# A change to a kernel

A Trainium2 kernel in raw Bass. Each change is traced through the code before it is run; then its result is given, and at the end why.

## The inputs

From the reference program:

~~~python
D_MODEL = 1024
BATCH = 1
SEQ = 1024
DEPTH = 1
DEC_BATCH = 8
DEC_SEQ = 8
PAST_LEN = 8192
PAGE_SIZE = 128
EPS = 1e-6
MIX_WIDTH = D_MODEL
POOL_WIDTH = MIX_WIDTH // 2
POOL_WINDOWS = (2, 4, 8, 16)
POOL_GROUPS = len(POOL_WINDOWS)
POOL_GROUP = POOL_WIDTH // POOL_GROUPS
POOL_MAX_WIN = max(POOL_WINDOWS)
GLA_HEADS = 4
GLA_V_WIDTH = MIX_WIDTH - POOL_WIDTH
GLA_QK_WIDTH = GLA_V_WIDTH // 2
GLA_DK = GLA_QK_WIDTH // GLA_HEADS
GLA_DV = GLA_V_WIDTH // GLA_HEADS
GLA_LOWRANK = 16
GLA_GATE_NORM = 16.0
GLA_CHUNK = 32
IN_WIDTH = POOL_WIDTH + 2 * GLA_QK_WIDTH + 2 * GLA_V_WIDTH + GLA_LOWRANK
N_EXPERT_GROUPS = 4
EXPERTS_PER_GROUP = 4
N_EXPERTS = N_EXPERT_GROUPS * EXPERTS_PER_GROUP
EXPERT_TOP_K = 2
D_EXPERT = D_MODEL // 2
kernel_name = "hymba_pool_gla_hiermoe_step"
_drawn_inputs = setup_inputs
def setup_inputs(seed: int = 0) -> dict:
    key = jax.random.key(seed)
    ks = jax.random.split(key, 24)
    f32 = jnp.float32
    def nrm(k, shape, scale):
        return jax.random.normal(k, shape, f32) * scale
    return {
        "x_prompt": nrm(ks[0], (BATCH, SEQ, D_MODEL), 1.0),
        "x_sample": nrm(ks[1], (DEC_BATCH, DEC_SEQ, D_MODEL), 1.0),
        "state_pool": nrm(ks[2], (DEPTH, DEC_BATCH, POOL_MAX_WIN - 1, POOL_WIDTH), 1.0),
        "state_gla": nrm(ks[3], (DEPTH, DEC_BATCH, GLA_HEADS, GLA_DK, GLA_DV), 0.5),
        "norm1_g": 1.0 + nrm(ks[4], (DEPTH, D_MODEL), 0.05),
        "w_in": nrm(ks[5], (DEPTH, D_MODEL, IN_WIDTH), D_MODEL ** -0.5),
        "w_gk2": nrm(ks[6], (DEPTH, GLA_LOWRANK, GLA_QK_WIDTH), GLA_LOWRANK ** -0.5),
        "b_gk": nrm(ks[7], (DEPTH, GLA_QK_WIDTH), 0.1),
        "w_pool": nrm(ks[8], (DEPTH, POOL_GROUPS, POOL_GROUP, POOL_GROUP), POOL_GROUP ** -0.5),
        "pool_scale": 1.0 + nrm(ks[9], (DEPTH, POOL_WIDTH), 0.1),
        "gla_norm_g": 1.0 + nrm(ks[10], (DEPTH, GLA_DV), 0.05),
        "w_out": nrm(ks[11], (DEPTH, MIX_WIDTH, D_MODEL), MIX_WIDTH ** -0.5),
        "norm2_g": 1.0 + nrm(ks[12], (DEPTH, D_MODEL), 0.05),
        "w_router_group": nrm(ks[13], (DEPTH, D_MODEL, N_EXPERT_GROUPS), D_MODEL ** -0.5),
        "b_router_group": nrm(ks[14], (DEPTH, N_EXPERT_GROUPS), 0.01),
        "w_router_expert": nrm(ks[15], (DEPTH, D_MODEL, N_EXPERTS), D_MODEL ** -0.5),
        "b_router_expert": nrm(ks[16], (DEPTH, N_EXPERTS), 0.01),
        "w_gate": nrm(ks[17], (DEPTH, N_EXPERTS, D_MODEL, D_EXPERT), D_MODEL ** -0.5),
        "w_up": nrm(ks[18], (DEPTH, N_EXPERTS, D_MODEL, D_EXPERT), D_MODEL ** -0.5),
        "w_down": nrm(ks[19], (DEPTH, N_EXPERTS, D_EXPERT, D_MODEL), D_EXPERT ** -0.5),
        "final_g": 1.0 + nrm(ks[20], (D_MODEL,), 0.05),
    }
def setup_inputs(seed=0):
    import zlib
    import numpy as np
    out = dict(_drawn_inputs(seed))
    spreads = {}
    factors = {'b_router_group': 3.231, 'b_router_expert': 7.606}
    for name, (base, spread) in spreads.items():
        noise = np.random.default_rng([zlib.crc32(name.encode()), seed]).standard_normal(out[name].shape)
        drawn = base * np.exp(spread * noise) if base else spread * noise
        out[name] = __import__('jax').numpy.asarray(drawn.astype(out[name].dtype))
    for name, factor in factors.items():
        out[name] = (out[name] * factor).astype(out[name].dtype)
    return out
~~~

## The kernel

This version passes the check below. Parts that the changes do not touch are left out, as marked.

~~~python
from contextlib import ExitStack
import concourse.bass as bass
from concourse import mybir
from concourse.alu_op_type import AluOpType as ALU
F32 = mybir.dt.float32
F32R = mybir.dt.float32r
BF16 = mybir.dt.bfloat16
I32 = mybir.dt.int32
ACT = mybir.ActivationFunctionType
AX = mybir.AxisListType
P = 128
D = 1024
KC = D // P
SEQ = 1024
DEC_B, DEC_T = 8, 8
NS = DEC_B * DEC_T
N = SEQ + NS
TT = 9
# ... lines 19 to 21 left out
PG = 4
# ... lines 23 to 27 left out
U_W = U_S + DEC_B * SEG
HEADS = 4
DK, DV = 64, 128
LR = 16
NG, NE = 4, 16
# ... lines 33 to 36 left out
SB = 32
W = 160
W2 = W - P
assert 4 * W2 == P
PARTS = 6
# ... lines 42 to 47 stand in the diff
    w_out = A["w_out"].rearrange("l (k p) n -> p (l k) n", p=P)
    x_rows = [A["x_prompt"][0, i * P:(i + 1) * P, :] for i in range(TT - 1)]
    x_rows.append(A["x_sample"].rearrange("a t d -> (a t) d"))
    h2_dram = nc.dram_tensor("h2_rows", [N, D], F32).ap()
    sums_dram = nc.dram_tensor("sums", [N, D], F32).ap()
    with ExitStack() as whole:
        def sb(name, shape, dt=F32, ctx=whole):
            return ctx.enter_context(nc.sbuf_tensor(name, shape, dt))
        def sem(name):
            return whole.enter_context(nc.semaphore(name))
        bank = [whole.enter_context(nc.psum_tensor(f"bank{i}", [P, 512], F32)) for i in range(8)]
        ident = sb("ident", [P, P])
        onesf = sb("onesf", [P, P])
        eps_c = sb("eps_c", [P, 1])
        rank_m = sb("rank_m", [P, NE * TT])
        table = sb("table", [P, NE, TT, PARTS], BF16)
        iota_w = sb("iota_w", [P, 2 * P])
        steps = sb("steps", [1, 2], I32)
        once = sb("once", [P, 1])
        x1 = sb("x1", [P, TT, D])
        with ExitStack() as before_uT:
            halves = sb("halves", [P, 11 * 1024], F32R, ctx=before_uT)
        uT = sb("uT", [P, PG, U_W])
        gT = sb("gT", [P, HEADS, N])
# ... lines 72 to 91 stand in the diff
    v = sb("v", [P, TT, 512], ctx=c1)
    lr_or_decay = sb("lr_or_decay", [P, N], ctx=c1)
    lrT = lr_or_decay
    X_AT = (0, 1, 2, 5, 6)
# ... lines 96 to 183 left out
    def v_tokens(n, half):
        at = 8192 + (2048, 0, 1024)[n % 3] + 512 * half
# ... lines 186 to 236 left out
    GC = 17
    @blk.sync
    def _(sp):
# ... lines 240 to 267 left out
        last = [index[("k", 1, 2)], index[("q", 1, 2)], index[("v", 0, 8)], index[("v", 0, 8)],
# ... lines 269 to 285 left out
    def _(pe):
# ... lines 287 to 296 left out
        def group(kind, m, b):
# ... lines 298 to 318 left out
            elif kind == "q":
                tn = BLK[b][1]
                for k in range(KC):
                    pe.wait_ge(s_ql, KC * (b + 1) + k + 1)
                    whi, wlo = [q_weights(k, half)[:, m * P:(m + 1) * P] for half in range(2)]
# ... lines 324 to 636 left out
    def _(dve):
        chain = [0]
        def link(ins):
            chain[0] += 1
            ins.then_inc(s_d, 1)
            dve.wait_ge(s_d, chain[0])
# ... lines 643 to 756 left out
        def decayed_q(c):
# ... lines 758 to 762 left out
            for a in range(2):
                rows = slice(64 * a, 64 * a + 64)
# ... lines 765 to 782 left out
        def state(c):
            dve.wait_ge(s_o, c + 1)
            for h in range(HEADS):
                p, a = h // 2, 64 * (h % 2)
                add = bank[3][a:a + 64, p * 256 + 2 * a:p * 256 + 2 * a + DV]
# ... lines 788 to 794 left out
        def out_norm(c):
            n = ROWS[c]
            dve.wait_ge(s_rs, c + 1)
            O_, R_ = bank[2][:, :], rs
            dst = v[:, c, :] if c < TT - 1 else R_
            dst = dst.rearrange("p (h t) -> p h t", h=HEADS)[:, :, 0:n]
# ... lines 801 to 874 left out
        def state_add(b):
            dve.wait_ge(s_ku, b + 1)
            for a in range(2):
                src = bank[[0, 3][b % 2]][64 * a:64 * a + 64, :].rearrange("p (q x) -> p q x", q=2)[
# ... lines 879 to 902 left out
        nc.vector.tensor_tensor(gT[:, :, SEQ:N], gT[:, :, SEQ:N], rs.rearrange("p (h t) -> p h t", t=P)[:, :, 0:NS],
                                ALU.mult)
        for b in range(4, DEC_B):
            state_add(b)
# ... lines 907 to 916 stand in the diff
    h2T = sb("h2T", [P, 2, KC, P], ctx=c2)
    g2b = sb("g2b", [P, D], ctx=c2)
    rb = sb("rb", [P, NG + NE], ctx=c2)
    ssq = sb("ssq2", [P, TT], ctx=c2)
    root = sb("root2", [P, TT], ctx=c2)
    rstd = sb("rstd2", [P, TT], ctx=c2)
    L = sb("L", [P, TT, NG + NE], ctx=c2)
# ... lines 924 to 951 stand in the diff
    rlim = sb("rlim", [P, 8], ctx=c2)
    r_c = sem("r_c")
# ... lines 954 to 960 stand in the diff
    r_xout = sem("r_xout")
    r_ah, r_al = sem("r_ah"), sem("r_al")
    r_gc, r_d, r_ex, r_exd, r_m, r_rk, r_hf = [sem(x) for x in ("r_gc", "r_d", "r_ex", "r_exd", "r_m", "r_rk", "r_hf")]
# ... lines 964 to 973 stand in the diff
        nc.gpsimd.memset(rlim[:], 0.0).then_inc(r_gc, 1)
        nc.gpsimd.iota(first[:], [[-1, 4]], base=4, channel_multiplier=0,
                       allow_small_or_imprecise_dtypes=True).then_inc(r_gc, 1)
        nc.gpsimd.iota(table[:, :, :, 0], [[0, NE], [1, TT]], base=1, channel_multiplier=0,
                       allow_small_or_imprecise_dtypes=True).then_inc(r_gc, 1)
        nc.gpsimd.iota(iota_w[:, 0:P], [[1, P]], base=0, channel_multiplier=0,
                       allow_small_or_imprecise_dtypes=True).then_inc(r_gc, 1)
        nc.gpsimd.iota(iota_w[:, P:], [[0, P // W2], [1, W2]], base=P, channel_multiplier=0,
# ... lines 982 to 989 stand in the diff
                       allow_small_or_imprecise_dtypes=True).then_inc(r_gc, 1)
        nc.gpsimd.memset(later[:, :, 0:1], 0.0).then_inc(r_fl, 1)
        nc.gpsimd.memset(later[:, :, 3:4], 1.0).then_inc(r_fl, 1)
        pool.wait_ge(r_exd, 2)
        nc.gpsimd.tensor_tensor(both[:], oh1[:], oh2[:], ALU.add).then_inc(r_fl, 1)
        pool.wait_ge(r_fl, 3)
        nc.gpsimd.tensor_copy(later[:, :, 1:2], both[:, :, 0:1]).then_inc(r_fl, 1)
        nc.gpsimd.tensor_tensor(later[:, :, 2:3], both[:, :, 0:1], both[:, :, 1:2], ALU.add).then_inc(r_fl, 1)
# ... lines 998 to 1003 stand in the diff
        sp.wait_ge(r_wz, 1)
        with nc.allow_non_contiguous_dma(reason="router weights, 16 and 64 bytes a row"):
            sp.dma_start(wr[:, :, 0:NG], A["w_router_group"][0].rearrange("(k p) n -> p k n", p=P)).then_inc(r_c, 16)
            sp.dma_start(wr[:, :, NG:NG + NE], A["w_router_expert"][0].rearrange("(k p) n -> p k n", p=P)).then_inc(r_c, 16)
        sp.dma_start(rb[:, 0:NG], A["b_router_group"].broadcast_to([P, NG])).then_inc(r_c, 16)
        sp.dma_start(rb[:, NG:], A["b_router_expert"].broadcast_to([P, NE])).then_inc(r_c, 16)
        for i in range(TT):
            sp.dma_start(x1[0:ROWS[i], i, :], x_rows[i]).then_inc(r_xt[i], 16)
# ... lines 1012 to 1016 left out
        for u in (4, 5):
            dst, src = expert_unit(A, ring, wdn, u, 0)
            sp.dma_start(dst, src).then_inc(e_w[u], 16)
        sp.wait_ge(r_wl, 2 * KC)
        for u in range(4):
            dst, src = expert_unit(A, ring, wdn, u, 0)
# ... lines 1023 to 1032 left out
    def _(pe):
# ... lines 1034 to 1084 left out
            if h == 1 and i >= 1:
                router(i - 1)
        router(TT - 1)
        logits(TT - 2)
# ... lines 1089 to 1098 stand in the diff
            r = ROWS[i]
            if i >= 2:
                act.wait_ge(r_st, i - 1)
# ... lines 1102 to 1147 left out
    def _(dve):
        chain = [0]
        def link(ins):
            chain[0] += 1
            ins.then_inc(r_d, 1)
            dve.wait_ge(r_d, chain[0])
        def logit_out(i):
            r = ROWS[i]
            dve.wait_ge(r_lg, i + 1)
            nc.vector.tensor_tensor(L[0:r, i, :], bank[7][0:r, 0:NG + NE], rb[0:r, :], ALU.add).then_inc(r_lgev, 1)
        def strips_out(i):
            r = ROWS[i]
            dve.wait_ge(r_st, i + 1)
# ... lines 1161 to 1169 stand in the diff
            nc.vector.tensor_tensor(alo[:, n % 2, 0:4, 0:r], uT[:, :, t0:t0 + r],
                                    ahi[:, n % 2, 0:4, 0:r].bitcast(F32), ALU.subtract)
            nc.vector.tensor_tensor(alo[:, n % 2, 4:8, 0:r], gT[:, :, t0:t0 + r],
                                    ahi[:, n % 2, 4:8, 0:r].bitcast(F32), ALU.subtract).then_inc(r_al, 1)
        def weights_lo(h):
            for k in range(KC):
                dve.wait_ge(r_wh, KC * h + k + 1)
                nc.vector.tensor_tensor(wlo[:, k, :].rearrange("p (u n) -> p u n", u=2),
                                        ring[:, 2 * h:2 * h + 2, k, :],
                                        whi[:, k, :].bitcast(F32).rearrange("p (u n) -> p u n", u=2),
                                        ALU.subtract).then_inc(r_wl, 1)
        def residual(n):
            h, i = n // TT, n % TT
            r = ROWS[i]
            dve.wait_ge(r_xt[i], 16)
            dve.wait_ge(r_y, n + 1)
            nc.vector.tensor_tensor(x1[0:r, i, h * 512:(h + 1) * 512], x1[0:r, i, h * 512:(h + 1) * 512],
# ... lines 1187 to 1192 stand in the diff
                residual(n - 1)
        weights_lo(1)
        residual(TT - 1)
        for i in range(TT):
# ... lines 1197 to 1216 left out
        def b(ap, shape):
            return ap.unsqueeze(2).broadcast_to(shape)
# ... lines 1219 to 1226 left out
        nc.vector.tensor_tensor(t4[:], gl, b(s1[:], [P, TT, NG]), ALU.subtract).then_inc(r_exd, 1)
        link(nc.vector.tensor_tensor(pr[:], el.rearrange("p t (g j) -> p t g j", g=NG),
                                     ohg[:].unsqueeze(3).broadcast_to([P, TT, NG, 4]), ALU.mult))
        link(nc.vector.tensor_reduce(es[:], pr[:].rearrange("p t g j -> p t j g"), axis=AX.X, op=ALU.add))
        pick(oh1, es[:], s1)
        link(nc.vector.scalar_tensor_tensor(out=es[:], in0=oh1[:], scalar=-3e38, in1=es[:], op0=ALU.mult, op1=ALU.add))
# ... lines 1233 to 1271 stand in the diff
    block.close()
    c2.close()
def expert_unit(A, ring, wdn, u, e):
    if u < 4:
        w = (A["w_gate"], A["w_up"])[u % 2].rearrange("l e (k p) n -> (l e) p k n", p=P)
# ... lines 1277 to 1289 stand in the diff
    base = sb("base", [P, 2], ctx=c3)
    skip = sb("skip", [P, 2], ctx=c3)
    below = sb("below", [P, 2], ctx=c3)
    to = sb("to", [P, 4, 2], ctx=c3)
    lists = sb("lists", [P, 4, 2], I32, ctx=c3)
    lists_next = sb("lists_next", [P, 4, 2], I32, ctx=c3)
    lists_now = sb("lists_now", [P, 4, 2], I32, ctx=c3)
    weight = sb("weight", [P, 2], ctx=c3)
    weight_next = sb("weight_next", [P, 2], ctx=c3)
    weight_now = sb("weight_now", [P, 2], ctx=c3)
    sg = sb("sg", [P, 2, W], ctx=c3)
# ... lines 1301 to 1307 stand in the diff
    z2 = sb("z2", [P, CW], ctx=c3)
    ot2 = sb("ot2", [P, CW], ctx=c3)
    squares2 = sb("squares2", [P, CW], ctx=c3)
    ssq = sb("ssq3", [P, 4], ctx=c3)
    root = sb("root3", [P, 2], ctx=c3)
    rstd = sb("rstd3", [P, 2], ctx=c3)
# ... lines 1314 to 1328 stand in the diff
    e_old, e_z, e_sq, e_sql, e_s0 = sem("e_old"), sem("e_z"), sem("e_sq"), sem("e_sql"), sem("e_s0")
    e_ms, e_rt, e_rs, e_ot = sem("e_ms"), sem("e_rt"), sem("e_rs"), sem("e_ot")
    e_sum, e_out, e_fin = sem("e_sum"), sem("e_out"), sem("e_fin")
    block = ExitStack()
# ... lines 1333 to 1335 left out
    def last_step(eng):
        return eng.value_load(steps[0:1, 1:2], min_val=NE - 1, max_val=NE * ROUNDS - 1)
    @blk.sync
    def _(sp):
# ... lines 1340 to 1345 left out
        with sp.Fori(0, n - 1) as i:
            e = (i + 1) % NE
            for u in range(6):
# ... lines 1349 to 1351 left out
                    sp.wait_ge(e_yl, i + 1)
                    sp.wait_ge(e_wl, i * 4 + 4)
                dst, src = expert_unit(A, ring, wdn, u, bass.ds(e, 1))
# ... lines 1355 to 1375 stand in the diff
                    oob_is_err=False).then_inc(signal, 16)
        def send_results(signal):
            send(2, y_prompt, SEQ, ot, ot2[:], signal)
            send(3, y_sample, NS, ot, ot2[:], signal)
        def hold():
            nc.gpsimd.tensor_tensor(hold_at[:], ident[:, 0:1], ident[:, 1:2], ALU.add).then_inc(e_hold, 1)
# ... lines 1382 to 1392 stand in the diff
        rows_x()
        pool.wait_ge(e_hold, 3)
        pool.wait_ge(e_next, 2)
# ... lines 1396 to 1424 left out
        send_results(e_fin)
        pool.wait_ge(e_fin, 64)
        pool.wait_ge(e_xg, n * 16 + 16)
# ... lines 1428 to 1434 stand in the diff
                                         facts[:, t, :], start=t == 0, stop=t == TT - 1)
            x.then_inc(e_ix, 1)
        def rows_in(left):
# ... lines 1438 to 1455 left out
        def down(h, k):
            hi, lo = hs[:, k, 0, :], hs[:, k, 1, :]
            whi, wlo = [w[:, k, h * 512:(h + 1) * 512] for w in (wdhi, wdlo)]
# ... lines 1459 to 1463 left out
        def left_down():
            for k in range(4):
                for j in range(4):
                    at = (k % 2) * D + j * CW
# ... lines 1468 to 1473 left out
        def step(i, first, last):
            pe.wait_ge(e_xe, i * 3 + 3)
            for f in range(4):
                pe.wait_ge(e_h, i * 4 + (1 if f < 2 else f))
                if f % 2 == 0:
                    pe.wait_ge(e_w[f], i * 16 + 16)
                    pe.wait_ge(e_w[f + 1], i * 16 + 16)
# ... lines 1481 to 1494 stand in the diff
            left_down()
            for h in range(2):
                for k in range(4):
                    if h == 0:
                        pe.wait_ge(e_wl, i * 4 + k + 1)
                        pe.wait_ge(e_hl, i * 4 + k + 1)
# ... lines 1501 to 1515 stand in the diff
        pe.wait_ge(e_sql, n)
# ... lines 1517 to 1523 stand in the diff
                nc.scalar.activation(sg[:, f % 2, :], bank[f % 2][:, 0:W], ACT.Silu).then_inc(e_si, 1)
                for k in ((0,), (1,), (2, 3), ())[f]:
                    if k % 2 == 0:
                        act.wait_ge(e_w[4 + k // 2], i * 16 + 16)
                    nc.scalar.copy(wdhi[:, k, :], wdn[:, k // 2, (k % 2) * D:(k % 2 + 1) * D]).then_inc(e_wh, 1)
                act.wait_ge(e_h, i * 4 + f + 2)
                nc.scalar.copy(hs[:, f, 0, :], hid[:, f, 0:P]).then_inc(e_hh, 1)
# ... lines 1531 to 1533 left out
            for h in range(2):
                act.wait_ge(e_z, i * 3 + h + 3)
                nc.scalar.activation(squares[:, h * 512:(h + 1) * 512], z[:, h * 512:(h + 1) * 512], ACT.Square,
                                     scale=D ** -0.5, accum_out=ssq[:, h:h + 1]).then_inc(e_sq, 1)
# ... lines 1538 to 1540 left out
            act.wait_ge(e_ms, i + 1)
            nc.scalar.activation(root[:, 1:2], bank[6][:, 2 * P:2 * P + 1], ACT.Sqrt, bias=eps_c[:]).then_inc(e_rt, 1)
    @blk.vector
# ... lines 1544 to 1550 stand in the diff
            nc.vector.tensor_scalar(rank_m[:, bass.ds(e * TT, TT)], rank_m[:, bass.ds(e * TT, TT)], float(-W), None,
                                    ALU.add).then_inc(e_rk, 1)
        def indices(s):
            sums = bank[7][:, 0:2 * PARTS].rearrange("p (c f) -> p c f", c=2)
            nc.vector.tensor_scalar(far[:], sums[:, :, 0], 0.0, FAR, ALU.is_equal, ALU.mult)
            nc.vector.tensor_reduce(weight[:], sums[:, :, 2:5], axis=AX.X, op=ALU.add)
            nc.vector.tensor_scalar(skip[:], sums[:, :, 5], once[:], None, ALU.mult)
            nc.vector.tensor_scalar(tok[:], sums[:, :, 0], float(P), None, ALU.mult).then_inc(e_far, 1)
            dve.wait_ge(e_far, s * 6 + 1)
            nc.vector.tensor_tensor(tok[:], tok[:], sums[:, :, 1], ALU.add).then_inc(e_far, 1)
            dve.wait_ge(e_far, s * 6 + 2)
            nc.vector.scalar_tensor_tensor(out=base[:], in0=tok[:], scalar=float(-P), in1=far[:], op0=ALU.add,
                                           op1=ALU.add)
            nc.vector.tensor_scalar(to[:, 0, :], tok[:], float(-P), 0.0, ALU.add, ALU.max).then_inc(e_far, 1)
            dve.wait_ge(e_far, s * 6 + 3)
            nc.vector.scalar_tensor_tensor(out=to[:, 2, :], in0=base[:], scalar=once[:], in1=skip[:], op0=ALU.add,
                                           op1=ALU.subtract).then_inc(e_far, 1)
            nc.vector.tensor_tensor(to[:, 1, :], base[:], skip[:], ALU.add)
            dve.wait_ge(e_far, s * 6 + 4)
            nc.vector.tensor_scalar(below[:], to[:, 2, :], float(SEQ), 4 * FAR, ALU.is_lt, ALU.mult).then_inc(e_far, 1)
            dve.wait_ge(e_far, s * 6 + 5)
            nc.vector.scalar_tensor_tensor(out=to[:, 3, :], in0=to[:, 2, :], scalar=float(-SEQ), in1=below[:],
                                           op0=ALU.add, op1=ALU.add).then_inc(e_far, 1)
            dve.wait_ge(e_far, s * 6 + 6)
            nc.vector.tensor_copy(lists[:, :, 0], to[:, :, 0])
            nc.vector.scalar_tensor_tensor(out=lists[:, :, 1], in0=to[:, :, 1], scalar=4.0,
                                           in1=chunk[:].broadcast_to([P, 4]), op0=ALU.mult,
                                           op1=ALU.add).then_inc(e_idx, 1)
# ... lines 1579 to 1597 stand in the diff
                nc.vector.tensor_copy(xT[:, 4 * h:4 * h + 4, 0:P],
                                      bank[4 + h][:, :].rearrange("p (k t) -> p k t", t=P)).then_inc(e_xe, 1)
            dve.wait_ge(e_xt, base + 3)
            nc.vector.tensor_copy(xT[:, :, P:W].rearrange("p (j h) t -> p h j t", h=2),
                                  bank[6][:, 0:KC * W2].rearrange("p (h j t) -> p h j t", h=2, t=W2)
                                  ).then_inc(e_xe, 1)
        def gated_lo(i, f):
            dve.wait_ge(e_hh, i * 4 + f + 1)
            nc.vector.tensor_tensor(hs[:, f, 1, :], hid[:, f, 0:P], hs[:, f, 0, :].bitcast(F32),
                                    ALU.subtract).then_inc(e_hl, 1)
        def weights_lo(i, k):
# ... lines 1609 to 1636 stand in the diff
            if not last:
                x_out(i * 3 + 3)
            dve.wait_ge(e_free, i + 1)
            dve.wait_ge(e_next, i * 2 + 2)
            nc.vector.tensor_copy(lists_now[:], lists_next[:]).then_inc(e_now, 1)
            nc.vector.tensor_copy(weight_now[:], weight_next[:]).then_inc(e_now, 1)
# ... lines 1643 to 1660 left out
            for h in range(2):
# ... lines 1662 to 1665 left out
                if h == 0:
                    dve.wait_ge(e_sq, i * 2 + 1)
                    nc.vector.tensor_tensor(ssq[:, 3:4], ssq[:, 0:1], eps_c[:], ALU.add).then_inc(e_s0, 1)
            dve.wait_ge(e_z, i * 3 + 4)
            for c, (out, src, g) in enumerate(((ot, z, gfb), (ot2[:], z2[:], gf2[:]))):
                dve.wait_ge(e_rt, i * 2 + c + 1)
                nc.vector.reciprocal(rstd[:, c:c + 1], root[:, c:c + 1]).then_inc(e_rs, 1)
# ... lines 1673 to 1681 stand in the diff
        "gla_norm_g", "w_out", "norm2_g", "w_router_group", "b_router_group", "w_router_expert", "b_router_expert",
        "w_gate", "w_up", "w_down", "final_g"]
_OUTS = [(1, SEQ, D), (DEC_B, DEC_T, D), (1, 1, HIST, PW), (1, 1, HEADS, DK, DV), (1, DEC_B, HIST, PW),
# ... lines 1685 to 1700 left out
~~~

## The check

Each version is built for the chip and then run in the instruction-level simulator with its race detector on. The run must end, and the outputs must be finite and agree with the reference within bounds. A version can fail by a data race, a semaphore race, a deadlock, NaN or inf, wrong values, a read of memory that it has not written, or a refusal by the build. The simulator fills memory that was never written with NaN and refuses most reads of bytes that still belong to an earlier tile.

## Change 1, to the kernel above

~~~diff
--- before.py
+++ after.py
@@ -42,6 +42,27 @@
 CW = D // 4
 FAR = float(4 * N)
 ROUNDS = -(-N // W)
+class Weighing:
+    def __init__(self, room):
+        at = [0]
+        def take(n):
+            at[0] += n
+            return room[:, at[0] - n:at[0]]
+        self.picks = take(2 * TT * NE).rearrange("p (a t e) -> p a t e", a=2, t=TT)
+        self.pr = take(TT * NE).rearrange("p (t g j) -> p t g j", t=TT, g=NG)
+        self.t4 = take(TT * NG).rearrange("p (t g) -> p t g", t=TT)
+        self.s1, self.s2, self.gp, self.w1 = take(TT), take(TT), take(TT), take(TT)
+class First:
+    def __init__(self, big, split, chunk, tok0, lists0, e_oh, e_ix0, e_idx0, e_xg, e_xl):
+        self.xg, self.xg2 = big[:, 0:D], big[:, D:D + CW]
+        self.xT = big[:, 1280:1280 + KC * W].rearrange("p (k t) -> p k t", k=KC)
+        self.oh = big[:, 2560:2560 + TT * P].bitcast(BF16).rearrange("p (t c) -> p t c", t=TT)
+        self.split = split
+        self.wdhi = split[:, 1, :].rearrange("p (k n) -> p k n", k=4)
+        self.chunk, self.tok0, self.lists0 = chunk, tok0, lists0
+        self.e_oh, self.e_ix0, self.e_idx0, self.e_xg, self.e_xl = e_oh, e_ix0, e_idx0, e_xg, e_xl
+def expert_rows(t):
+    return t.rearrange("t (c d) -> (t c) d", d=CW)
 def program(nc, A, O):
     C_U, C_Q, C_K, C_V, C_G, C_L = 0, 512, 768, 1024, 1536, 2048
     w_in = A["w_in"].rearrange("l (k p) n -> p (l k) n", p=P)
@@ -72,20 +93,29 @@
         S0 = sb("S0", [P, DEC_B, 2, DV])
         Sp = sb("Sp", [P, 2, DV])
         ring = sb("ring", [P, 4, KC, 256])
+        with ExitStack() as before_hT:
+            split = sb("split", [P, 2, 4096], F32R, ctx=before_hT)
+        big = sb("big", [P, KC * N])
+        chunk = sb("chunk", [P, 1])
+        tok0 = sb("tok0", [P, 2])
+        lists0 = sb("lists0", [P, 2], I32)
         s_w = [sem(f"s_w{j}") for j in range(4)]
-        b1_all(nc, A, O, S0, Sp, s_w, halves, sb, sem, bank, ident, onesf, eps_c, uT, gT, ring, x1, w_in, w_out, x_rows,
+        b1_all(nc, A, O, S0, Sp, s_w, halves, big, sb, sem, bank, ident, onesf, eps_c, uT, gT, ring, x1, w_in, w_out, x_rows,
                (C_U, C_Q, C_K, C_V, C_G, C_L))
         wdn = sb("wdn", [P, 2, 2048])
         e_w = [sem(f"e_w{u}") for u in range(6)]
+        weighing = Weighing(big[:, 8192:])
+        rows_0 = First(big, split, chunk, tok0, lists0, sem("e_oh"), sem("e_ix0"), sem("e_idx0"), sem("e_xg"), sem("e_xl"))
         b2_all(nc, A, O, S0, Sp, s_w, sb, sem, e_w, wdn, bank, ident, onesf, eps_c, uT, gT, ring, x1, x_rows, h2_dram,
-               sums_dram, rank_m, table, iota_w, steps, once)
-        b3_all(nc, A, O, sb, sem, e_w, ring, wdn, bank, ident, eps_c, x1, h2_dram, sums_dram, rank_m, table, iota_w, steps, once)
-def b1_all(nc, A, O, S0, Sp, s_w, halves, sb, sem, bank, ident, onesf, eps_c, uT, gT, ring, x1, w_in, w_out, x_rows, cols):
+               sums_dram, rank_m, table, iota_w, steps, once, weighing, rows_0)
+        b3_all(nc, A, O, sb, sem, e_w, ring, wdn, bank, ident, eps_c, x1, h2_dram, sums_dram, rank_m, table, iota_w, steps,
+               once, weighing, rows_0)
+def b1_all(nc, A, O, S0, Sp, s_w, halves, big, sb, sem, bank, ident, onesf, eps_c, uT, gT, ring, x1, w_in, w_out, x_rows, cols):
     C_U, C_Q, C_K, C_V, C_G, C_L = cols
     c1 = ExitStack()
     POOL_AT = U_W - U_P
     scratch = x1[:, :, :].rearrange("p a b -> p (a b)")
-    hT = sb("hT", [P, KC, N], ctx=c1)
+    hT = big[:].rearrange("p (k t) -> p k t", k=KC)
     qT = sb("qT", [P, 2, N], ctx=c1)
     kT = sb("kT", [P, 2, N], ctx=c1)
     bT = scratch[:, 5120:5120 + 2 * N].rearrange("p (a t) -> p a t", a=2)
@@ -907,10 +937,9 @@
     block.close()
     c1.close()
 def b2_all(nc, A, O, S0, Sp, s_w, sb, sem, e_w, wdn, bank, ident, onesf, eps_c, uT, gT, ring, x1, x_rows, h2_dram,
-           sums_dram, rank_m, table, iota_w, steps, once):
+           sums_dram, rank_m, table, iota_w, steps, once, weighing, rows_0):
     c2 = ExitStack()
-    whi = sb("whi", [P, KC, 512], F32R, ctx=c2)
-    wlo = sb("wlo", [P, KC, 512], F32R, ctx=c2)
+    whi, wlo = [rows_0.split[:, j, :].rearrange("p (k n) -> p k n", k=KC) for j in range(2)]
     ahi = sb("ahi", [P, 2, KC, P], F32R, ctx=c2)
     alo = sb("alo", [P, 2, KC, P], F32R, ctx=c2)
     h2 = sb("h2", [P, 2, D], ctx=c2)
@@ -924,28 +953,22 @@
     before = sb("before", [P, P], BF16, ctx=c2)
     onesb = sb("onesb", [P, P], BF16, ctx=c2)
     first = sb("first", [P, 4], ctx=c2)
-    M = sb("M", [P, TT, NE], ctx=c2)
-    picks = sb("picks", [P, 2, TT, NE], ctx=c2)
+    picks = weighing.picks
     M1, M2 = picks[:, 0, :, :], picks[:, 1, :, :]
-    wr = picks[:].rearrange("p a t e -> p (a t e)")[:, 0:KC * SB].rearrange("p (k c) -> p k c", k=KC)
+    wr = picks.rearrange("p a t e -> p (a t e)")[:, 0:KC * SB].rearrange("p (k c) -> p k c", k=KC)
     later = sb("later", [P, TT, 4], ctx=c2)
     both = sb("both", [P, TT, 4], ctx=c2)
     Mb = sb("Mb", [P, TT, NE], BF16, ctx=c2)
-    Mp = sb("Mp", [P, TT + 1, NE], BF16, ctx=c2)
-    t4 = sb("t4", [P, TT, NG], ctx=c2)
+    t4 = weighing.t4
     ohg = sb("ohg", [P, TT, NG], ctx=c2)
     oh1 = sb("oh1", [P, TT, 4], ctx=c2)
     oh2 = sb("oh2", [P, TT, 4], ctx=c2)
     es = sb("es", [P, TT, 4], ctx=c2)
-    pr = sb("pr", [P, TT, 4, 4], ctx=c2)
-    rank = pr[:].rearrange("p t g j -> p t (g j)")
-    strips = pr[:].rearrange("p t g j -> p (t g j)")[:, 0:P]
+    pr = weighing.pr
+    rank = pr.rearrange("p t g j -> p t (g j)")
+    strips = pr.rearrange("p t g j -> p (t g j)")[:, 0:P]
     fold = es[:].rearrange("p t j -> p (t j)")[:, 0:SB]
-    w1 = sb("w1", [P, TT], ctx=c2)
-    w2 = sb("w2", [P, TT], ctx=c2)
-    s1 = sb("s1", [P, TT], ctx=c2)
-    s2 = sb("s2", [P, TT], ctx=c2)
-    gp = sb("gp", [P, TT], ctx=c2)
+    s1, s2 = weighing.s1, weighing.s2
     mx = sb("mx", [P, TT], ctx=c2)
     full = sb("full", [P, NE], ctx=c2)
     mxc = sb("mxc", [P, 2], ctx=c2)
@@ -954,7 +977,7 @@
     s_states = sem("s_states")
     r_y, r_x1, r_ssq, r_root, r_h2, r_tr, r_trev, r_lg, r_lgev = [sem(x) for x in (
         "r_y", "r_x1", "r_ssq", "r_root", "r_h2", "r_tr", "r_trev", "r_lg", "r_lgev")]
-    r_fl = sem("r_fl")
+    r_fl, r_ck = sem("r_fl"), sem("r_ck")
     r_wz, r_fold, r_st, r_stev = sem("r_wz"), sem("r_fold"), sem("r_st"), sem("r_stev")
     r_hout = [sem(f"r_hout{j}") for j in range(2)]
     r_wh, r_wl, r_wu = sem("r_wh"), sem("r_wl"), sem("r_wu")
@@ -964,10 +987,13 @@
     r_xt = [sem(f"r_xt{i}") for i in range(TT)]
     block = ExitStack()
     blk = block.enter_context(nc.Block())
-    GC = 12
+    GC = 11
     @blk.gpsimd
     def _(pool):
-        nc.gpsimd.memset(wr[:], 0.0).then_inc(r_wz, 1)
+        nc.gpsimd.memset(wr, 0.0).then_inc(r_wz, 1)
+        for k in range(4):
+            nc.gpsimd.memset(rows_0.chunk[k * W2:(k + 1) * W2, :], float(k)).then_inc(r_ck, 1)
+        pool.wait_ge(r_ck, 4)
         nc.gpsimd.memset(before[:], 1.0).then_inc(r_gc, 1)
         nc.gpsimd.memset(onesb[:], 1.0).then_inc(r_gc, 1)
         nc.gpsimd.memset(L[:], 0.0).then_inc(r_gc, 1)
@@ -982,8 +1008,7 @@
                        allow_small_or_imprecise_dtypes=True).then_inc(r_gc, 1)
         nc.gpsimd.iota(table[:, :, :, 1], [[0, NE], [0, TT]], base=0, channel_multiplier=1,
                        allow_small_or_imprecise_dtypes=True).then_inc(r_gc, 1)
-        nc.gpsimd.memset(Mp[:], 0.0).then_inc(r_gc, 1)
-        pool.wait_ge(r_gc, 10)
+        pool.wait_ge(r_gc, 9)
         nc.gpsimd.affine_select(out=before[:], in_=before[:], pattern=[[1, P]], compare_op=ALU.is_gt, fill=0.0,
                                 base=0, channel_multiplier=-1).then_inc(r_gc, 1)
         nc.gpsimd.iota(rlim[:, 0:ROUNDS], [[W, ROUNDS]], base=0, channel_multiplier=0,
@@ -998,6 +1023,14 @@
         pool.wait_ge(r_fl, 5)
         nc.gpsimd.tensor_copy(table[:, :, :, 5].rearrange("p (g j) t -> p t g j", g=NG),
                               later[:].unsqueeze(2).broadcast_to([P, TT, NG, 4])).then_inc(r_fl, 1)
+        for j in range(2):
+            pool.wait_ge(r_hout[j], 16 * len(range(j, TT, 2)))
+        pool.wait_ge(rows_0.e_idx0, 1)
+        for dst, src, which, signal in ((rows_0.xg, h2_dram, 0, rows_0.e_xg),
+                                        (rows_0.xg2, expert_rows(h2_dram), 1, rows_0.e_xl)):
+            nc.gpsimd.indirect_dma_start(
+                out=dst, out_offset=None, in_=src,
+                in_offset=bass.IndirectOffsetOnAxis(ap=rows_0.lists0[:, which:which + 1], axis=0)).then_inc(signal, 16)
     @blk.sync
     def _(sp):
         sp.dma_start(g2b[:], A["norm2_g"].broadcast_to([P, D])).then_inc(r_c, 16)
@@ -1089,10 +1122,20 @@
         partial_logits(TT - 1)
         logits(TT - 1)
         pe.wait_ge(r_m, 1)
-        nc.tensor.matmul(bank[7][:, 0:TT * NE], onesb[:], Mp[:, 0:TT, :].rearrange("p t e -> p (t e)"),
-                         start=True, stop=False)
-        nc.tensor.matmul(bank[7][:, 0:TT * NE], before[:], Mb[:].rearrange("p t e -> p (t e)"), start=False, stop=True)
-        nc.tensor.matmul(bank[6][:, 0:NE], onesb[:], Mp[:, TT, :], start=True, stop=True).then_inc(r_rk, 1)
+        nc.tensor.matmul(bank[7][:, 0:TT * NE], before[:], Mb[:].rearrange("p t e -> p (t e)"), start=True, stop=False)
+        for t in range(TT - 1):
+            m = nc.tensor.matmul(bank[7][:, (t + 1) * NE:TT * NE].rearrange("p (t e) -> p t e", e=NE), onesb[:],
+                                 Mb[:, t:t + 1, :].broadcast_to([P, TT - 1 - t, NE]), start=False, stop=t == TT - 2)
+        m.then_inc(r_rk, 1)
+        for t in range(TT):
+            m = nc.tensor.matmul(bank[6][:, 0:NE], onesb[:], Mb[:, t, :], start=t == 0, stop=t == TT - 1)
+        m.then_inc(r_rk, 1)
+        pe.wait_ge(rows_0.e_oh, 1)
+        for c in range(2):
+            for t in range(TT):
+                m = nc.tensor.matmul(bank[5][:, 2 * c:2 * c + 2], rows_0.oh[:, t, c * P:(c + 1) * P], table[:, 0, t, 0:2],
+                                     start=t == 0, stop=t == TT - 1)
+        m.then_inc(rows_0.e_ix0, 1)
     @blk.scalar
     def _(act):
         def transposed(i):
@@ -1161,9 +1204,6 @@
             if i >= 1:
                 dve.wait_ge(r_lg, i)
             nc.vector.tensor_copy(strips[:, 0:r], bank[6][:, 0:r]).then_inc(r_stev, 1)
-        dve.wait_ge(r_gc, GC)
-        nc.vector.tensor_reduce(fold, ident[:].rearrange("p (j c) -> p c j", j=4), axis=AX.X,
-                                op=ALU.add).then_inc(r_fold, 1)
         def tile_lo(n):
             r, t0 = ROWS[n % TT], n % TT * P
             dve.wait_ge(r_ah, n + 1)
@@ -1187,6 +1227,9 @@
                                     bank[n % 4][0:r, :], ALU.add).then_inc(r_x1, 1)
         tile_lo(0)
         weights_lo(0)
+        nc.vector.tensor_reduce(fold, ident[:].rearrange("p (j c) -> p c j", j=4), axis=AX.X,
+                                op=ALU.add).then_inc(r_fold, 1)
+        dve.wait_ge(r_gc, GC)
         for n in range(1, TT + 1):
             tile_lo(n)
             if n < TT:
@@ -1233,39 +1276,32 @@
         pick(oh2, es[:], s2)
         nc.vector.tensor_tensor(s2[:], s2[:], s1[:], ALU.subtract).then_inc(r_exd, 1)
         for oh, m in ((oh1, M1), (oh2, M2)):
-            link(nc.vector.tensor_tensor(m[:].rearrange("p t (g j) -> p t g j", g=NG),
+            link(nc.vector.tensor_tensor(m.rearrange("p t (g j) -> p t g j", g=NG),
                                          ohg[:].unsqueeze(3).broadcast_to([P, TT, NG, 4]),
                                          oh[:].unsqueeze(2).broadcast_to([P, TT, NG, 4]), ALU.mult))
         link(nc.vector.memset(M1[NS:P, TT - 1, :], 0.0))
         link(nc.vector.memset(M2[NS:P, TT - 1, :], 0.0))
-        link(nc.vector.tensor_tensor(M[:], M1[:], M2[:], ALU.add))
-        link(nc.vector.tensor_copy(Mb[:], M[:]))
-        for t in range(TT):
-            x = nc.vector.tensor_tensor(Mp[:, t + 1, :], Mp[:, t, :], Mb[:, t, :], ALU.add)
-            if t < TT - 1:
-                link(x)
-        x.then_inc(r_m, 1)
-        dve.wait_ge(r_ex, 2)
-        link(nc.vector.tensor_reduce(gp[:], t4[:], axis=AX.X, op=ALU.add))
-        link(nc.vector.tensor_scalar(s1[:], s2[:], 1.0, None, ALU.add))
-        link(nc.vector.tensor_tensor(s1[:], s1[:], gp[:], ALU.mult))
-        link(nc.vector.reciprocal(w1[:], s1[:]))
-        link(nc.vector.tensor_tensor(w2[:], w1[:], s2[:], ALU.mult))
-        for m, w in ((M1, w1), (M2, w2)):
-            link(nc.vector.tensor_tensor(m[:], m[:], b(w[:], [P, TT, NE]), ALU.mult))
-        rest = pr[:].rearrange("p t g j -> p (t g j)").rearrange("p (e t) -> p e t", e=NE)
-        link(nc.vector.tensor_tensor(rest, M1[:].rearrange("p t e -> p e t"), M2[:].rearrange("p t e -> p e t"), ALU.add))
-        for part in (2, 3, 4):
-            link(nc.vector.tensor_copy(table[:, :, :, part], rest))
-            if part < 4:
-                link(nc.vector.tensor_tensor(rest, rest, table[:, :, :, part], ALU.subtract))
+        nc.vector.tensor_tensor(Mb[:], M1, M2, ALU.add).then_inc(r_m, 1)
+        dve.wait_ge(r_m, 1)
         dve.wait_ge(r_rk, 1)
-        link(nc.vector.tensor_copy(rank.rearrange("p t e -> p (t e)"), bank[7][:, 0:TT * NE]))
-        link(nc.vector.scalar_tensor_tensor(out=rank, in0=rank, scalar=1.0, in1=M[:], op0=ALU.add, op1=ALU.mult))
+        link(nc.vector.scalar_tensor_tensor(out=rank, in0=bank[7][:, 0:TT * NE].rearrange("p (t e) -> p t e", e=NE),
+                                            scalar=1.0, in1=Mb[:], op0=ALU.add, op1=ALU.mult))
         link(nc.vector.tensor_scalar(rank_m[:].rearrange("p (e t) -> p t e", e=NE), rank, -1.0, None, ALU.add))
+        nc.vector.tensor_tensor(rows_0.oh, iota_w[:].unsqueeze(1).broadcast_to([P, TT, 2 * P]),
+                                rank_m[:, 0:TT].unsqueeze(2).broadcast_to([P, TT, 2 * P]),
+                                ALU.is_equal).then_inc(rows_0.e_oh, 1)
+        dve.wait_ge(r_rk, 2)
         link(nc.vector.tensor_reduce(mxc[:, 0:1], bank[6][:, 0:NE], axis=AX.X, op=ALU.max))
         link(nc.vector.tensor_scalar(rlim[:, 0:ROUNDS], rlim[:, 0:ROUNDS], mxc[:, 0:1], float(NE), ALU.is_lt, ALU.mult))
         link(nc.vector.tensor_reduce(mxc[:, 1:2], rlim[:, 0:ROUNDS], axis=AX.X, op=ALU.add))
+        ids = bank[5][:, 0:4].rearrange("p (c f) -> p c f", c=2)
+        tok, lists0 = rows_0.tok0, rows_0.lists0
+        dve.wait_ge(rows_0.e_ix0, 1)
+        link(nc.vector.tensor_scalar(tok[:], ids[:, :, 0], float(P), float(-P), ALU.mult, ALU.add))
+        link(nc.vector.tensor_tensor(tok[:], tok[:], ids[:, :, 1], ALU.add))
+        nc.vector.tensor_scalar(lists0[:, 0:1], tok[:, 0:1], 0.0, None, ALU.max)
+        link(nc.vector.tensor_scalar(tok[:, 1:2], tok[:, 1:2], 0.0, 4.0, ALU.max, ALU.mult))
+        nc.vector.tensor_tensor(lists0[:, 1:2], tok[:, 1:2], rows_0.chunk[:], ALU.add).then_inc(rows_0.e_idx0, 1)
         link(nc.vector.tensor_copy(steps[0:1, 0:1], mxc[0:1, 1:2]))
         link(nc.vector.tensor_scalar(steps[0:1, 1:2], mxc[0:1, 1:2], -1.0, None, ALU.add))
         link(nc.vector.tensor_scalar(once[:], mxc[:, 1:2], float(NE), FAR, ALU.is_le, ALU.mult))
@@ -1277,13 +1313,10 @@
         return ring[:, u, :, :], w[e, :, :, (u // 2) * 256:(u // 2 + 1) * 256]
     w = A["w_down"].rearrange("l e (k p) n -> (l e) p k n", p=P)
     return wdn[:, u - 4, :].rearrange("p (k n) -> p k n", k=2), w[e, :, 2 * (u - 4):2 * (u - 3), :]
-def b3_all(nc, A, O, sb, sem, e_w, ring, wdn, bank, ident, eps_c, rows, h2_dram, sums_dram, rank_m, table, iota_w, steps, once):
+def b3_all(nc, A, O, sb, sem, e_w, ring, wdn, bank, ident, eps_c, rows, h2_dram, sums_dram, rank_m, table, iota_w, steps,
+           once, weighing, rows_0):
     c3 = ExitStack()
-    xg = sb("xg", [P, D], ctx=c3)
-    xg2 = sb("xg2", [P, CW], ctx=c3)
-    chunk = sb("chunk", [P, 1], ctx=c3)
-    xT = sb("xT", [P, KC, W], ctx=c3)
-    oh = sb("oh", [P, TT, 2 * P], BF16, ctx=c3)
+    xg, xg2, xT, oh, wdhi, chunk = rows_0.xg, rows_0.xg2, rows_0.xT, rows_0.oh, rows_0.wdhi, rows_0.chunk
     facts = sb("facts", [P, TT, PARTS], BF16, ctx=c3)
     far = sb("far", [P, 2], ctx=c3)
     tok = sb("tok", [P, 2], ctx=c3)
@@ -1301,7 +1334,7 @@
     hold_at = sb("hold_at", [P, 1], ctx=c3)
     hid = sb("hid", [P, 4, W], ctx=c3)
     hs = sb("hs", [P, 4, 2, P], F32R, ctx=c3)
-    wdhi = sb("wdhi", [P, 4, D], F32R, ctx=c3)
+    w2 = sb("w2", [P, TT], ctx=c3)
     wdlo = sb("wdlo", [P, 4, D], F32R, ctx=c3)
     old, z, ot, squares, gfb = [rows[:, j, :] for j in range(5)]
     old2 = sb("old2", [P, CW], ctx=c3)
@@ -1314,15 +1347,14 @@
     same1 = sb("same1", [P, W2], ctx=c3)
     same = sb("same", [P, 4, W2], ctx=c3)
     gf2 = sb("gf2", [P, CW], ctx=c3)
-    e_oh, e_ix, e_idx = sem("e_oh"), sem("e_ix"), sem("e_idx")
+    e_oh, e_ix, e_idx = rows_0.e_oh, sem("e_ix"), sem("e_idx")
     e_free = sem("e_free")
     e_far, e_next, e_now = sem("e_far"), sem("e_next"), sem("e_now")
     e_hold = sem("e_hold")
     e_rk = sem("e_rk")
-    e_chunk = sem("e_chunk")
+    e_d, e_wt = sem("e_d"), sem("e_wt")
     e_g, e_same = sem("e_g"), sem("e_same")
-    e_xg, e_xl, e_xt, e_xe = sem("e_xg"), sem("e_xl"), sem("e_xt"), sem("e_xe")
-    e_sent = sem("e_sent")
+    e_xg, e_xl, e_xt, e_xe = rows_0.e_xg, rows_0.e_xl, sem("e_xt"), sem("e_xe")
     e_gu, e_si, e_h = sem("e_gu"), sem("e_si"), sem("e_h")
     e_hh, e_hl, e_wh, e_wl = sem("e_hh"), sem("e_hl"), sem("e_wh"), sem("e_wl")
     e_y, e_yl = sem("e_y"), sem("e_yl")
@@ -1355,21 +1387,19 @@
                 sp.dma_start(dst, src.rearrange("o p k n -> p (o k) n")).then_inc(e_w[u], 16)
     @blk.gpsimd
     def _(pool):
-        def parts(t):
-            return t.rearrange("t (c d) -> (t c) d", d=CW)
         y_prompt, y_sample = O[0][0], O[1].rearrange("a t d -> (a t) d")
         def fetch(dst, src, lst, which, signal):
             nc.gpsimd.indirect_dma_start(out=dst, out_offset=None, in_=src,
                                          in_offset=bass.IndirectOffsetOnAxis(ap=lst[:, 0, which:which + 1], axis=0)
                                          ).then_inc(signal, 16)
         def rows_x():
-            fetch(xg[:], h2_dram, lists, 0, e_xg)
-            fetch(xg2[:], parts(h2_dram), lists, 1, e_xl)
+            fetch(xg, h2_dram, lists, 0, e_xg)
+            fetch(xg2, expert_rows(h2_dram), lists, 1, e_xl)
         def rows_old():
             fetch(old, sums_dram, lists_next, 0, e_old)
-            fetch(old2[:], parts(sums_dram), lists_next, 1, e_old)
+            fetch(old2[:], expert_rows(sums_dram), lists_next, 1, e_old)
         def send(kind, dst, rows, main, left, signal):
-            for which, (to_, src, last) in enumerate(((dst, main, rows - 1), (parts(dst), left, 4 * rows - 1))):
+            for which, (to_, src, last) in enumerate(((dst, main, rows - 1), (expert_rows(dst), left, 4 * rows - 1))):
                 nc.gpsimd.indirect_dma_start(
                     out=to_, in_=src, in_offset=None, bounds_check=last,
                     out_offset=bass.IndirectOffsetOnAxis(ap=lists_now[:, kind, which:which + 1], axis=0),
@@ -1382,11 +1412,6 @@
         n = count(pool)
         pool.sem_inc(e_free, 1)
         pool.sem_inc(e_hold, 2)
-        for k in range(4):
-            nc.gpsimd.memset(chunk[k * W2:(k + 1) * W2, :], float(k)).then_inc(e_chunk, 1)
-        pool.wait_ge(e_idx, 1)
-        rows_x()
-        nc.gpsimd.memset(hold_at[:], 0.0).then_inc(e_sent, 1)
         pool.wait_ge(e_idx, 2)
         pool.wait_ge(e_xt, 3)
         hold()
@@ -1428,7 +1453,7 @@
         pool.wait_ge(e_xl, n * 16 + 16)
     @blk.tensor
     def _(pe):
-        def indices():
+        def indices(facts):
             for c in range(2):
                 for t in range(TT):
                     x = nc.tensor.matmul(bank[7][:, PARTS * c:PARTS * (c + 1)], oh[:, t, c * P:(c + 1) * P],
@@ -1481,14 +1506,21 @@
                 if f == 1:
                     pe.wait_ge(e_z, i * 3 + 1)
                 gate_up(f, 0)
+                if first and f == 0:
+                    pe.wait_ge(e_wt, 1)
+                    indices(table[:, 0, :, :])
                 gate_up(f, 1)
+                if first and f == 1:
+                    pe.wait_ge(e_oh, 2)
+                    pe.wait_ge(e_idx, 1)
+                    indices(facts)
                 if f == 0 and not first:
                     pe.wait_ge(e_sql, i)
                     left_sums()
             if not last:
                 pe.wait_ge(e_oh, i + 3)
                 pe.wait_ge(e_idx, i + 2)
-                indices()
+                indices(facts)
                 pe.wait_ge(e_xg, i * 16 + 32)
                 rows_in(i * 16 + 32)
             pe.wait_ge(e_h, i * 4 + 5)
@@ -1501,15 +1533,10 @@
                     down(h, k)
         n = count(pe)
         m = last_step(pe)
-        pe.wait_ge(e_oh, 1)
-        indices()
         pe.wait_ge(e_xg, 16)
         rows_in(16)
-        pe.wait_ge(e_oh, 2)
-        pe.wait_ge(e_idx, 1)
-        indices()
+        step(0, True, False)
         pe.wait_ge(e_same, 3)
-        step(0, True, False)
         with pe.Fori(1, n - 1) as i:
             step(i, False, False)
         step(m, False, True)
@@ -1517,7 +1544,16 @@
         left_sums()
     @blk.scalar
     def _(act):
+        def xT_out():
+            for h in range(2):
+                act.wait_ge(e_xt, h + 1)
+                nc.scalar.copy(xT[:, 4 * h:4 * h + 4, 0:P],
+                               bank[4 + h][:, :].rearrange("p (k t) -> p k t", t=P)).then_inc(e_xe, 1)
+            act.wait_ge(e_xt, 3)
+            nc.scalar.copy(xT[:, :, P:W].rearrange("p (j h) t -> p h j t", h=2),
+                           bank[6][:, 0:KC * W2].rearrange("p (h j t) -> p h j t", h=2, t=W2)).then_inc(e_xe, 1)
         n = count(act)
+        xT_out()
         with act.Fori(0, n) as i:
             for f in range(4):
                 act.wait_ge(e_gu, i * 4 + f + 1)
@@ -1544,7 +1580,7 @@
     def _(dve):
         def onehot(e):
             nc.vector.tensor_copy(facts[:], table[:, bass.ds(e, 1), :, :].rearrange("p o t f -> p (o t) f"))
-            nc.vector.tensor_tensor(oh[:], iota_w[:].unsqueeze(1).broadcast_to([P, TT, 2 * P]),
+            nc.vector.tensor_tensor(oh, iota_w[:].unsqueeze(1).broadcast_to([P, TT, 2 * P]),
                                     rank_m[:, bass.ds(e * TT, TT)].unsqueeze(2).broadcast_to([P, TT, 2 * P]),
                                     ALU.is_equal).then_inc(e_oh, 1)
         def lower(e):
@@ -1579,19 +1615,37 @@
         n = count(dve)
         dve.sem_inc(e_h, 1)
         dve.sem_inc(e_z, 1)
-        nc.vector.memset(bank[7][:, 0:2 * PARTS], 0.0)
-        onehot(0)
-        dve.wait_ge(e_oh, 1)
+        chain = [0]
+        def link(ins):
+            chain[0] += 1
+            ins.then_inc(e_d, 1)
+            dve.wait_ge(e_d, chain[0])
+        def weigh():
+            picks, t4, s1, s2, gp, w1 = (weighing.picks, weighing.t4, weighing.s1, weighing.s2, weighing.gp, weighing.w1)
+            M1, M2 = picks[:, 0, :, :], picks[:, 1, :, :]
+            link(nc.vector.tensor_reduce(gp, t4, axis=AX.X, op=ALU.add))
+            link(nc.vector.tensor_scalar(s1, s2, 1.0, None, ALU.add))
+            link(nc.vector.tensor_tensor(s1, s1, gp, ALU.mult))
+            link(nc.vector.reciprocal(w1, s1))
+            link(nc.vector.tensor_tensor(w2[:], w1, s2, ALU.mult))
+            for m, w in ((M1, w1), (M2, w2[:])):
+                link(nc.vector.tensor_tensor(m, m, w.unsqueeze(2).broadcast_to([P, TT, NE]), ALU.mult))
+            rest = weighing.pr.rearrange("p t g j -> p (t g j)").rearrange("p (e t) -> p e t", e=NE)
+            link(nc.vector.tensor_tensor(rest, M1.rearrange("p t e -> p e t"), M2.rearrange("p t e -> p e t"), ALU.add))
+            for part in (2, 3, 4):
+                x = nc.vector.tensor_copy(table[:, :, :, part], rest)
+                if part < 4:
+                    link(x)
+                    link(nc.vector.tensor_tensor(rest, rest, table[:, :, :, part], ALU.subtract))
+            x.then_inc(e_wt, 1)
+        weigh()
         lower(0)
-        dve.wait_ge(e_ix, 1)
-        dve.wait_ge(e_chunk, 4)
-        indices(0)
         nc.vector.memset(ssq[:], 0.0).then_inc(e_same, 1)
         nc.vector.tensor_reduce(same1[:], ident[:].rearrange("p (j t) -> p t j", j=4), axis=AX.X,
                                 op=ALU.add).then_inc(e_same, 1)
         dve.wait_ge(e_same, 2)
         nc.vector.tensor_copy(same[:], same1[:].unsqueeze(1).broadcast_to([P, 4, W2])).then_inc(e_same, 1)
-        dve.wait_ge(e_g, 80)
+        m = last_step(dve)
         def x_out(base):
             for h in range(2):
                 dve.wait_ge(e_xt, base + h + 1)
@@ -1609,28 +1663,35 @@
             dve.wait_ge(e_wh, i * 4 + k + 1)
             nc.vector.tensor_tensor(wdlo[:, k, :], wdn[:, k // 2, (k % 2) * D:(k % 2 + 1) * D],
                                     wdhi[:, k, :].bitcast(F32), ALU.subtract).then_inc(e_wl, 1)
-        dve.wait_ge(e_sent, 1)
-        onehot(1)
-        x_out(0)
-        dve.wait_ge(e_oh, 2)
-        lower(1)
-        dve.wait_ge(e_xg, 16)
-        dve.wait_ge(e_xl, 16)
-        dve.wait_ge(e_idx, 1)
-        nc.vector.tensor_copy(lists_next[:], lists[:]).then_inc(e_next, 1)
-        nc.vector.tensor_copy(weight_next[:], weight[:]).then_inc(e_next, 1)
-        dve.wait_ge(e_next, 2)
-        dve.wait_ge(e_ix, 2)
-        indices(1)
-        m = last_step(dve)
-        onehot(2)
-        dve.wait_ge(e_oh, 3)
-        lower(2)
-        def step(i, last):
+        def first_lists():
+            dve.wait_ge(e_ix, 1)
+            dve.wait_ge(e_wt, 1)
+            indices(0)
+            dve.wait_ge(e_rk, 1)
+            onehot(1)
+        def next_lists():
+            dve.wait_ge(e_oh, 2)
+            lower(1)
+            dve.wait_ge(e_idx, 1)
+            nc.vector.tensor_copy(lists_next[:], lists[:]).then_inc(e_next, 1)
+            nc.vector.tensor_copy(weight_next[:], weight[:]).then_inc(e_next, 1)
+            dve.wait_ge(e_next, 2)
+            dve.wait_ge(e_ix, 2)
+            indices(1)
+            dve.wait_ge(e_rk, 2)
+            onehot(2)
+            dve.wait_ge(e_oh, 3)
+            lower(2)
+            dve.wait_ge(e_g, 80)
+        def step(i, first, last):
+            if first:
+                first_lists()
             for f in range(4):
                 dve.wait_ge(e_si, i * 4 + f + 1)
                 nc.vector.tensor_tensor(hid[:, f, :], sg[:, f % 2, :], bank[f % 2][:, 256:256 + W],
                                         ALU.mult).then_inc(e_h, 1)
+                if first and f == 1:
+                    next_lists()
                 gated_lo(i, f)
                 for k in ((0,), (1,), (2, 3), ())[f]:
                     weights_lo(i, k)
@@ -1673,9 +1734,10 @@
                 dve.wait_ge(e_rs, i * 2 + c + 1)
                 nc.vector.scalar_tensor_tensor(out=out, in0=src, scalar=rstd[:, c:c + 1], in1=g,
                                                op0=ALU.mult, op1=ALU.mult).then_inc(e_ot, 1)
-        with dve.Fori(0, n - 1) as i:
-            step(i, False)
-        step(m, True)
+        step(0, True, False)
+        with dve.Fori(1, n - 1) as i:
+            step(i, False, False)
+        step(m, False, True)
     block.close()
     c3.close()
 _INS = ["x_prompt", "x_sample", "state_pool", "state_gla", "norm1_g", "w_in", "w_gk2", "b_gk", "w_pool", "pool_scale",
~~~

### Trace

1. The hunks in order.
- `Weighing` views `big[:, 8192:]`; `First` views `big[:, 0:3712]` (`xg`, `xg2`, `xT`, `oh`) and `split` (`wdhi`).
- `program`: `split` (F32R) sits in a closed `before_hT` scope, then `big`, `chunk`, `tok0`, `lists0`; new semaphore `e_ix0`, `e_idx0`.
- b1: `hT` becomes a view of `big`.
- b2: `whi`, `wlo` become views of `split`; `M`, `Mp` go; `r_ck` is new; `GC` 11.
- b2 Pool: `chunk` memsets, `r_gc` wait 9, first gathers into `xg`, `xg2`.
- b2 PE: new rank matmuls (banks 7, 6), index matmuls (bank 5).
- b2 DVE: `fold` moves; the weighing leaves; `oh`, `tok0`, `lists0` are computed.
- b3: the weighing on DVE (`e_d`, `e_wt`), `xT_out` on ACT, `indices` inside step 0 on PE, `first_lists`, `next_lists`; `e_chunk`, `e_sent` and the bank 7 memset go.

2. Layout inside `big`, 8 × 1088 = 8704 columns. `xg` 0–1023, `xg2` 1024–1279, `xT` 1280–2559, `oh` 2560–3711 (1152 fp32 = 9 × 256 bf16). `Weighing` takes 288 + 144 + 36 + 4 × 9 = 504 of the 512 columns from 8192. The ranges are disjoint and in bounds; `wr` needs 8 × 32 = 256 of 288.

3. Does `split` alias `big`? `before_hT` closes before `big` is allocated, so `split`'s bytes are released and `big` is the next allocation. Where the allocator puts `big` is not printed. With reuse from the released address, `split[:, 0]` is `big` 0–4095 and `split[:, 1]` is `big` 4096–8191. The offsets fit that reading: `Weighing` begins exactly at 8192, and the b3 views end at 3712, under `wdhi`. Consequences:
- `oh`, `xg`, `xg2` overlie `whi`. `oh` is written on DVE after the router chain, which depends on `r_lg`, hence on PE having finished the `w_out` matmuls; `weights_lo(1)` reads `whi` earlier on DVE, many `link` waits before. The gathers wait on `e_idx0`, later still.
- `whi` is rewritten under its own name in b2 before its reads (`r_wh`), `wlo` by `weights_lo`. `wdhi` is written by `nc.scalar.copy(wdhi[:, k, :], ...)` before `weights_lo(i, k)` reads it behind `e_wh`.
- Every `big` view is written under `big` before it is read: `oh` by `is_equal`, `xg` by the gather, `xT` by `xT_out`.

4. `r_gc` count. Printed increments before the wait: `before`, `onesb`, `L`, `rlim`, `first`, `table` part 0, two `iota_w`, `table` part 1 = 9. `affine_select` makes 10, the `rlim` iota 11 = `GC`. The four `chunk` memsets use `r_ck` and are awaited at once on Pool; DVE reads `chunk` after `wait_ge(r_gc, 11)`, whose increments come from Pool instructions issued after that wait. `fold` now precedes the `GC` wait, but reads only `ident` (from b1) and writes `es`, which no b2 Pool line writes.

5. Rank matmuls in bank 7. The first has `start=True` over columns 0–143 and sets all their bits. t = 0 adds column sums of tile 0 into columns 16–143; t = 7 adds tile 7 into 128–143. Tile j thus receives tiles below j plus the `before` prefix, as `Mp` gave. The moving operand broadcasts along a free dim with step 0; dim 0 stays the partitions. Bank 6 sums nine tiles, `r_rk` reaches 2, and the DVE waits 1 before bank 7 and 2 before bank 6. `Mb` holds 0/1, exact in bf16, and `dve.wait_ge(r_m, 1)` covers its same-engine read.

6. Bank 5 index groups. c = 0 completes at t = 8 before c = 1's `start=True` clears the bits; the Trainium skill's "PSUM — Partial Sum Buffer" says that clears bits, not data, so columns 0–1 survive. Its warning on two open groups does not apply to consecutive ones. An empty slot gives `tok` = 0 × 128 − 128 + 0, clamped to 0; the left list is 4·tok + chunk ≤ 4351, inside 4352 rows.

7. Same-engine neighbours on `tok`. After two links, `tensor_scalar(lists0[:, 0:1], tok[:, 0:1], ...)` reads column 0 while the next writes column 1: disjoint. That next one is linked before `lists0[:, 1:2]` reads it. `e_idx0` rides on the last write; `lists0[:, 0:1]` was issued before a linked DVE instruction, on a strict FIFO queue. The gathers also wait on `r_hout[0]` ≥ 80 and `r_hout[1]` ≥ 64, the full counts if each tile's store adds 16; the stores are left out.

8. Gathers across the block end. `e_xg` and `e_xl` reach 16 from b2; PE waits `e_xg` 16 and passes 16 to `rows_in`, whose body is left out. Totals are as before, since one `rows_x()` left b3.

9. Can step 0 cycle?
- ACT `xT_out` waits `e_xt` 1, 2, 3 and lifts `e_xe` to 3; PE step 0 passes, `e_h` is 1.
- DVE `weigh()` has no cross-engine wait; b2 ACT's `t4`, `s2` precede the block end. `e_wt` = 1, so PE runs `indices(table[:, 0])`, `e_ix` = 1, then `gate_up(0, 1)`.
- DVE `indices(0)`: `e_idx` = 1; `onehot(1)`: `e_oh` = 2 (1 came from b2). Products f = 0, 1 give `e_h` = 3.
- PE at f = 1 needs `e_h` ≥ 1, `e_z` ≥ 1, then `e_oh` 2, `e_idx` 1: `e_ix` = 2. DVE `next_lists` gives `e_idx` 2, `e_oh` 3.
- PE f = 2, 3 need `e_h` 2, 3. ACT's f = 1 copy needs `e_h` 3, already reached, so `gated_lo(0, 1)` finds `e_hh` 2.
- Pool waits `e_idx` 2, `e_xt` 3. No wait points backwards. Later trips keep `e_oh` i + 3, `e_idx` i + 2.

10. Overwrites. `onehot(1)` rewrites `oh` after `e_ix` 1, `onehot(2)` after `e_ix` 2. Bank 7 is rewritten by PE after `e_idx` 1, which follows DVE's reads through the `e_far` chain. `lists` is rewritten by `indices(1)` after `e_next` 2. `table` part 4 is copied into `facts` after `dve.wait_ge(e_wt, 1)`. `lower(0)` writes columns 0–8 of `rank_m`, last read in b2.

11. Removed lines. The bank 7 memset: PE writes columns 0–11 on all 128 partitions with `start=t == 0` before any read. The DVE waits on `e_xg`, `e_xl` guarded the first gather's read of `lists`; that gather now reads `lists0`, never rewritten. The `hold_at` memset: `hold()` writes it, and no printed line reads it. `e_same` 3 now follows step 0; `left_sums` runs only for `not first`. `e_g` 80 ends `next_lists`, ahead of the `gfb`, `gf2` reads. Whether `left_down` uses `same` is left out.

12. Bank 6 in b3: ACT reads it for `e_xe` 3, and PE waits for that before any later write. ACT and DVE touch different banks during `xT_out`.

13. Space: `big` (34 KiB) now outlives b1, but b2 drops `whi`, `wlo` (32 KiB) and b3 drops `xg`, `xT`, `oh`, `wdhi` (about 30 KiB). The total cannot be formed.

14. Weighing. No printed line shows a fault certain on every schedule. Possible ones, in order met: a build refusal over space or the broadcast moving operand, then the `split`/`big` overlay. The riskiest new access is the write of `oh` and the gathers over `whi`'s bytes, closed by the `r_lg` chain and `pool.wait_ge(rows_0.e_idx0, 1)`. The forecast is a pass.

Verdict before the run: it passes the check (chance of passing: 62 in 100).

### Result

The version failed with a data race.

~~~text
RaceCondition: Serialization hazard (Pool instruction with Q7 core 2 writing SBUF partitions 32-47 then Pool instruction with Q7 core 0 writing SBUF partitions 32-47): the earlier instruction is Pool instruction #26 and engine Pool is only synchronized with Pool instructions through #25 when the current instruction issues; two Q7 cores both reading, or both writing, the same 16 SBUF partitions at the same time can corrupt data and hang the Pool engine (seen on trn2 hardware). Make the Pool engine wait for the earlier instruction's completion before it issues the current one.
Earlier instruction:
I-2456 :  PL Memset out=[dt.float32@big_set+8192:[[8704, 128], [1, 256]]] mode=Const constant=0  update:S[r_wz]++1
Current instruction:
I-2458 :  PL Memset out=[dt.float32@chunk_set+32:[[1, 32], [1, 1]]] mode=Const constant=1065353216  update:S[r_ck]++1
~~~

## Trying a fix

The message sets Pool #26, I-2456, against I-2458. I-2456 is `nc.gpsimd.memset(wr, 0.0)`: it covers 128 partitions from 0, so core 2 writes partitions 32-47. I-2458 is the new `rows_0.chunk` memset for k = 1 (its constant is the bits of 1.0). `W2` is 32, so it starts at partition 32, and cores are counted from there: core 0 writes 32-47. Core 0 may get there while core 2 is still on `wr`. The change placed the loop behind that memset without a wait; `pool.wait_ge(r_ck, 4)` comes only after it. A repair must make Pool await `r_wz`, which rides on the `wr` memset. The four `chunk` memsets use disjoint partitions, and `r_ck` already guards `before`; the other printed Pool compute instructions start at partition 0.

~~~diff
--- before.py
+++ after.py
@@ -992,4 +992,5 @@
     def _(pool):
         nc.gpsimd.memset(wr, 0.0).then_inc(r_wz, 1)
+        pool.wait_ge(r_wz, 1)
         for k in range(4):
             nc.gpsimd.memset(rows_0.chunk[k * W2:(k + 1) * W2, :], float(k)).then_inc(r_ck, 1)
~~~

The wait holds every `chunk` memset until all cores have finished `wr`, which closes the pair for k = 1, 2 and 3. It adds no increment, so `r_gc`, `r_ck` and the waiter on SP keep their counts, and it depends only on the instruction just issued, so it cannot deadlock. Space is unchanged and the build has already got through. What remains is a later fault that this early stop hid, in the overlay of `split` and `big` or in step 0; a pass is likely. Chance of passing: 80 in 100.

The patched version passed the check.

The pass bears out that the `chunk` memsets for k = 1, 2 and 3 followed the `wr` memset without the order they needed; the patched version was not run on a chip. The try's "A repair must make Pool await `r_wz`" is too strong: moving the `chunk` loop together with `pool.wait_ge(r_ck, 4)` above the `wr` memset would also separate the pair. The new wait is a real order and cures the fault. It gives up the overlap of the `wr` memset with the four small ones, including k = 0, whose cores keep their own partitions and did not need it. The check asked for no other change.

## Why change 1 failed

The deciding rule comes from the message: two Q7 cores must not both write, or both read, the same 16 SBUF partitions at once, even at different bytes. The Trainium skill's "GPSIMD Engine Reference" says why program order does not help: a core starts its next instruction while others finish the last. Before the change these memsets followed only `count(pool)` and two `sem_inc` lines in b3's Pool stream. The message reports corruption and hangs on trn2.

The trace in hindsight. Step 4 stopped short, though the quoted sentence is true: "The four `chunk` memsets use `r_ck` and are awaited at once on Pool". That closes the memsets against what follows and against the DVE reader. It does not look at the neighbour above, `nc.gpsimd.memset(wr, 0.0).then_inc(r_wz, 1)`.

The printed hunk showed the asymmetry. `pool.wait_ge(r_ck, 4)` fences the slice writes from the full memsets below, while nothing fenced them from the one above; the only printed wait on `r_wz` in the failing version is `sp.wait_ge(r_wz, 1)`.

Step 14's "No printed line shows a fault certain on every schedule" is therefore false, and its forecast of a pass was wrong; it named the `oh` write and the gathers as the riskiest new access. Step 11's "`left_sums` runs only for `not first`" is also not exact: it is called once more after `pe.wait_ge(e_sql, n)`. That call follows the wait for `e_same` 3 too, so nothing fails by it. The counts in steps 2, 4, 6 and 7 recount correctly. The possible faults of step 14 (space, the broadcast operand, the `split`/`big` overlay) did not show in the patched version, which keeps those lines, built and passed the check.

To carry over. When two Pool compute instructions start at different partitions, so that the same 16 SBUF partitions fall to different Q7 cores, and both write or both read there, the Pool engine must wait for the earlier one's completion before it issues the later one, even where the tensors differ. For a moved instruction, check this against the Pool instructions before it and after it.
